# A change to a kernel

A Trainium2 kernel in raw Bass. Each change is traced through the code before it is run; then its result is given, and at the end why.

## The inputs

From the reference program:

~~~python
D_MODEL = 1024
BATCH = 1
SEQ = 512
DEPTH = 1
HEAD_DIM = 64
FOX_HEADS = 8
FOX_W = FOX_HEADS * HEAD_DIM
CONV_WIDTH = 512
CONV_K = 3
NSA_HEADS = 8
NSA_KV_GROUPS = 2
NSA_W = NSA_HEADS * HEAD_DIM
NSA_KV_W = NSA_KV_GROUPS * HEAD_DIM
CMP_LEN = 32
CMP_STRIDE = 16
SEL_LEN = 64
SEL_TOP = 16
WIN = 512
Q_BLOCK = 128
D_FF = 2816
FFN_CONV_K = 3
N_BRANCH = 3
EPS = 1e-6
NEG_INF = -1e30
FORCE_BONUS = 1e4
IN_SIZES = (D_MODEL, D_MODEL, D_MODEL,
            FOX_W, FOX_W, FOX_W, FOX_HEADS,
            CONV_WIDTH, CONV_WIDTH, CONV_WIDTH,
            NSA_W,
            NSA_KV_W, NSA_KV_W,
            NSA_KV_W, NSA_KV_W,
            NSA_KV_W, NSA_KV_W,
            NSA_HEADS * 3)
IN_DIM = sum(IN_SIZES)
FOX_F_OFFSET = 3 * D_MODEL + 3 * FOX_W
kernel_name = 'hybrid_fox_shortconv_nsa_block'
~~~

The reference program's inputs, by name, type and shape:

~~~text
x: float32 [1, 512, 1024]
norm_mix_g: float32 [1, 1024]
w_in: float32 [1, 1024, 7456]
b_in: float32 [1, 7456]
cmp_pe_k: float32 [1, 32, 64]
cmp_w1_k: float32 [1, 2048, 64]
cmp_w2_k: float32 [1, 64, 64]
cmp_pe_v: float32 [1, 32, 64]
cmp_w1_v: float32 [1, 2048, 64]
cmp_w2_v: float32 [1, 64, 64]
sc_conv_w: float32 [1, 3, 512]
w_br_a: float32 [1, 512, 1024]
w_br_b: float32 [1, 512, 1024]
w_br_c: float32 [1, 512, 1024]
w_o: float32 [1, 1024, 1024]
norm_ffn_g: float32 [1, 1024]
w_up: float32 [1, 1024, 5632]
ffn_conv_w: float32 [1, 3, 2816]
w_down: float32 [1, 2816, 1024]
norm_final_g: float32 [1024]
~~~

## The kernel

This version passes the check below. Parts that the changes do not touch are left out, as marked.

~~~python
import concourse.bass as bass
from concourse import mybir
from contextlib import ExitStack
D_MODEL = 1024
SEQ = 512
HEAD_DIM = 64
FOX_HEADS = 8
NSA_HEADS = 8
BR_W = 512
D_FF = 2816
CMP_LEN = 32
CMP_STRIDE = 16
EPS = 1e-6
NEG = -8e30
SCALE = HEAD_DIM ** -0.5
P128 = 128
KT = D_MODEL // P128
QT = SEQ // P128
FT = D_FF // P128
PAIRS = FOX_HEADS // 2
CH = KT * P128
O_GA, O_GB, O_GC = 0, D_MODEL, 2 * D_MODEL
O_FQ = 3 * D_MODEL
O_FK = O_FQ + BR_W
O_FV = O_FK + BR_W
O_FF = O_FV + BR_W
O_CB = O_FF + FOX_HEADS
O_CC = O_CB + BR_W
O_CX = O_CC + BR_W
O_NQ = O_CX + BR_W
O_KC = O_NQ + BR_W
O_VC, O_KS, O_VS, O_KW, O_VW = (O_KC + P128 * n for n in range(1, 6))
O_NG = O_VW + P128
C_GATE = 0
C_FQ, C_FK = 24, 28
C_CB, C_CC, C_CX = 32, 36, 40
# ... lines 37 to 43 left out
C_PEV = 3 * FT
# ... lines 45 to 65 left out
N_BLK = SEQ // CMP_STRIDE
CZ_W = 2 * N_BLK + 2
HALF_R = CMP_STRIDE // 2
P_LEN = [P128 * (i + 1) for i in range(QT)]
P_OFF = [0, 128, 384, 768]
P_ALL = sum(P_LEN)
T_LEN = [SEQ - P128 * j for j in range(QT)]
T_OFF = [0, 512, 1024, 896]
def hybrid_block(nc, x, norm_mix_g, w_in, b_in, cmp_pe_k, cmp_w1_k, cmp_w2_k, cmp_pe_v, cmp_w1_v,
                 cmp_w2_v, sc_conv_w, w_br_a, w_br_b, w_br_c, w_o, norm_ffn_g, w_up, ffn_conv_w,
                 w_down, norm_final_g, out):
    F = mybir.dt.float32
    R = mybir.dt.float32r
# ... lines 79 to 85 left out
    with ExitStack() as ctx:
        def sb(name, shape, dt=F, scope=ctx):
            return scope.enter_context(nc.sbuf_tensor(name, shape, dt))
        def sem(name):
            return ctx.enter_context(nc.semaphore(name))
        raw = sb("raw", [P128, 2, CH])
        w_hi = sb("w_hi", [P128, 2, CH], R)
        w_lo = sb("w_lo", [P128, 2, CH], R)
        with ExitStack() as s:
            y_out = sb("y_out", [P128, QT, D_MODEL], F, s)
            last_raw = sb("last_raw", [P128, D_MODEL], F, s)
            last_hi = sb("last_hi", [P128, D_MODEL], R, s)
            last_lo = sb("last_lo", [P128, D_MODEL], R, s)
        h_hi = sb("h_hi", [P128, KT, SEQ], R)
        h_lo = sb("h_lo", [P128, KT, SEQ], R)
        ident = sb("ident", [P128, P128])
        ones = sb("ones", [P128, P128])
        cols1 = sb("cols1", [P128, N_COLS1])
        cols2 = sb("cols2", [P128, N_COLS2])
# ... lines 105 to 118 left out
        br_hi = sb("br_hi", [P128, 2 * PAIRS, SEQ], R)
        br_lo = sb("br_lo", [P128, 2 * PAIRS, SEQ], R)
        att = ExitStack()
        q_hi = sb("q_hi", [P128, SEQ], R, att)
        q_lo = sb("q_lo", [P128, SEQ], R, att)
        nk_hi = sb("nk_hi", [P128, 4, SEQ], R, att)
        nk_lo = sb("nk_lo", [P128, 4, SEQ], R, att)
        vn = sb("vn", [P128, 2, 2, QT, P128], R, att)
# ... lines 127 to 134 left out
        pt_lo = sb("pt_lo", [P128, 2, P_ALL], R, att)
        pt_hi = sb("pt_hi", [P128, 2, P_ALL], R, att)
        mx2 = sb("mx2", [P128, 2, QT, 2], F, att)
        mx = sb("mx", [P128, 2, QT], F, att)
        neg_mx = sb("neg_mx", [P128, 2, QT], F, att)
        p_sum = sb("p_sum", [P128, 2, QT], F, att)
        p_inv = sb("p_inv", [P128, 2, QT], F, att)
# ... lines 142 to 157 stand in the diff
        hid_b = sb("hid_b", [HEAD_DIM, 2], F, att)
        hid_k = sb("hid_k", [HEAD_DIM, 2 * N_BLK], F, att)
        alibi = sb("alibi", [P128, 2, SEQ], F, att)
        pad_att = sb("pad_att", [P128, 16], F, att)
        with ExitStack() as s:
            fv_hi = sb("fv_hi", [P128, QT, BR_W], R, s)
            fv_lo = sb("fv_lo", [P128, QT, BR_W], R, s)
            vp = sb("vp", [P128, 2, QT, P128], R, s)
            k_hi = sb("k_hi", [P128, SEQ], R, s)
            k_lo = sb("k_lo", [P128, SEQ], R, s)
# ... lines 168 to 173 left out
            conv_u = sb("conv_u", [P128, SEQ], F, s)
            lg_t = sb("lg_t", [P128, QT, V2_W - V2_V], F, s)
            vb = sb("vb", [P128, BR_W + V2_W], F, s)
# ... lines 177 to 183 stand in the diff
            c_hi = sb("c_hi", [P128, PAIRS, SEQ], R, s)
            c_lo = sb("c_lo", [P128, PAIRS, SEQ], R, s)
            g_a = sb("g_a", [P128, SEQ], F, s)
# ... lines 187 to 189 left out
        att.close()
# ... lines 191 to 194 left out
        act_hi = sb("act_hi", [P128, FT, SEQ], R, ffn)
        act_lo = sb("act_lo", [P128, FT, SEQ], R, ffn)
# ... lines 197 to 204 left out
        S = [ctx.enter_context(nc.psum_tensor(f"s_bank{n}", [P128, SEQ], F)) for n in range(5)]
        O = ctx.enter_context(nc.psum_tensor("o_bank", [P128, SEQ], F))
        Z = [ctx.enter_context(nc.psum_tensor(f"z_bank{n}", [P128, SEQ], F)) for n in range(2)]
        banks = [*S, O, *Z]
# ... lines 209 to 218 left out
        consts = sem("consts")
# ... lines 220 to 233 left out
        vf_ready = sem("vf_ready"); vf_hi = sem("vf_hi"); vf_lo = sem("vf_lo")
        v2_ready = sem("v2_ready"); v2_hi = sem("v2_hi"); v2_lo = sem("v2_lo")
        q_hi_done = sem("q_hi_done"); k_hi_done = sem("k_hi_done"); nk_hi_done = sem("nk_hi_done")
# ... lines 237 to 243 stand in the diff
        exp_done = sem("exp_done")
        inv_ready = sem("inv_ready")
        normed = sem("normed")
# ... lines 247 to 254 left out
        gelu_done = sem("gelu_done")
        cmp_done = sem("cmp_done"); cmp_hi = sem("cmp_hi"); cmp_lo = sem("cmp_lo")
        c_scored = sem("c_scored"); c_step = sem("c_step"); c_exp = sem("c_exp")
        c_ready = sem("c_ready"); c_t = sem("c_t"); c_t_hi = sem("c_t_hi"); c_t_lo = sem("c_t_lo")
# ... lines 259 to 266 left out
        down_done = sem("down_done"); x2_turned = sem("x2_turned"); x2_kept = sem("x2_kept")
        last_loaded = sem("last_loaded"); last_hi_done = sem("last_hi_done"); last_lo_done = sem("last_lo_done")
        y_added = sem("y_added"); y_sqd = sem("y_sqd"); y_ms = sem("y_ms"); y_sqrt = sem("y_sqrt"); y_rs = sem("y_rs")
# ... lines 270 to 278 stand in the diff
            if b < 4:
                return tile[:, b // 2, SEQ * (b % 2):SEQ * (b % 2) + SEQ], S[b][:, :]
            return tile[:, :, 2 * SEQ:P_ALL], S[4][:, :].rearrange("p (a q) -> p a q", a=2)
# ... lines 282 to 285 left out
        def load_v2_part(queue, n, logits):
            k0, k1 = V2_K[n]
            to = raw[:, n % 2, 0:V2_W * (k1 - k0)].rearrange("p (k m) -> p k m", m=V2_W)
            if logits:
                cols, done = ((V2_V, O_FF, FOX_HEADS), (V2_V + FOX_HEADS, O_NG, 3 * NSA_HEADS)), lg_loaded[n]
            else:
                cols, done = ((0, O_VS, P128), (P128, O_VW, P128)), raw_loaded[n % 2]
            for c, o, m in cols:
                queue.dma_start(to[:, :, c:c + m], w_k[:, k0:k1, o:o + m]).then_inc(done, 16)
        @block.sync
        def _(sp):
# ... lines 297 to 301 left out
            def load8(n, slot, src, col):
                raw_free(n)
                for h in range(2):
                    sp.dma_start(view(slot, KT)[:, 4 * h:4 * h + 4, :],
                                 src[:, 4 * h:4 * h + 4, ds(col, P128)]).then_inc(raw_loaded[slot], 16)
            def load_nq(n, slot, t):
                raw_free(n)
                for g in range(2):
                    sp.dma_start(view(slot, KT)[:, :, 64 * g:64 * g + 64],
                                 w_k[:, :, ds(O_NQ + 256 * g + HEAD_DIM * t, HEAD_DIM)]).then_inc(raw_loaded[slot], 16)
# ... lines 312 to 318 left out
            rows = [(0, 32, b_in[O_GA:O_FV]), (C_CB, 12, b_in[O_CB:O_NQ]),
# ... lines 320 to 327 left out
            for c, n, src in rows:
                sp.dma_start(rows1[c:c + n, :], src.rearrange("(r m) -> r m", m=P128)).then_inc(rows_loaded, 16)
            for g in range(2):
                sp.dma_start(rows1[C_NQ:C_NQ + PAIRS, 64 * g:64 * g + 64],
                             b_in[O_NQ + 256 * g:O_NQ + 256 * g + 256].rearrange("(r m) -> r m", m=HEAD_DIM)) \
                    .then_inc(rows_loaded, 16)
            sp.dma_start(rows1[C_PEK:C_PEK + CMP_LEN, 0:HEAD_DIM], cmp_pe_k[0]).then_inc(rows_loaded, 16)
            sp.dma_start(rows2[C_PEV:C_PEV + CMP_LEN, 0:HEAD_DIM], cmp_pe_v[0]).then_inc(rows_loaded, 16)
            sp.dma_start(rows2[0:C_PEV, :], ffn_conv_w[0].rearrange("k (r m) -> (k r) m", m=P128)).then_inc(rows_loaded, 16)
# ... lines 337 to 434 left out
            sp.dma_start(g_out[:, :], norm_final_g.rearrange("(a n) -> a n", a=1).to_broadcast([P128, D_MODEL])).then_inc(g_loaded, 16)
            out_v = out[0].rearrange("(t p) n -> p t n", p=P128)
            for t in range(QT):
                for h, done in enumerate((y_low, y_high)):
                    sp.wait_ge(done, t + 1)
                    cols = slice(BR_W * h, BR_W * h + BR_W)
                    sp.dma_start(out_v[:, t, cols], y_out[:, t, cols]).then_inc(y_stored, 16)
            sp.wait_ge(y_stored, 32 * QT)
        @block.gpsimd
        def _(pool):
            def split_lo(slot, n, wide=CH):
                pool.wait_ge(hi_split, n + 1)
                pool.tensor_tensor(w_lo[:, slot, 0:wide], raw[:, slot, 0:wide], w_hi[:, slot, 0:wide].bitcast(F), ALU.subtract) \
                    .then_inc(lo_split, 1)
            pool.memset(rows1[:, HEAD_DIM:P128], 0.0).then_inc(rows_zero, 1)
            pool.memset(rows2[:, HEAD_DIM:P128], 0.0).then_inc(rows_zero, 1)
            pool.memset(ident[:, :], 0.0).then_inc(consts, 1)
            pool.memset(ones[:, :], 1.0).then_inc(consts, 1)
            pool.wait_ge(consts, 1)
            pool.affine_select(out=ident[:, :], in_=ident[:, :], compare_op=ALU.not_equal, fill=1.0,
                               base=0, pattern=[[-1, P128]], channel_multiplier=1).then_inc(consts, 1)
            pool.memset(tri[:, :], 0.0).then_inc(consts, 1)
            pool.memset(f_one[:, :], 1.0).then_inc(consts, 1)
            pool.memset(c_mask[:, :, :, :], 1.0).then_inc(consts, 1)
            pool.iota(c_bias[:, :, :, :], [[-P128, QT], [0, 2], [CMP_STRIDE, CMP_LEN]], base=CMP_LEN - 1,
                      channel_multiplier=-1, allow_small_or_imprecise_dtypes=True).then_inc(consts, 1)
            pool.wait_ge(consts, 7)
            pool.affine_select(out=tri[:, :], in_=tri[:, :], compare_op=ALU.is_ge, fill=NEG,
                               base=0, pattern=[[-1, P128]], channel_multiplier=1).then_inc(consts, 1)
            pool.affine_select(out=c_mask[:, :, :, :], in_=c_mask[:, :, :, :], compare_op=ALU.is_ge, fill=0.0,
                               base=1 - CMP_LEN, pattern=[[P128, QT], [0, 2], [-CMP_STRIDE, CMP_LEN]],
                               channel_multiplier=1).then_inc(consts, 1)
            for a in range(2):
                pool.tensor_scalar(c_bias[:, :, a, :], c_bias[:, :, a, :], 0.5 ** (1 + 4 * a), None, ALU.mult).then_inc(consts, 1)
            pool.wait_ge(consts, 11)
            pool.affine_select(out=c_bias[:, :, :, :], in_=c_bias[:, :, :, :], compare_op=ALU.is_ge, fill=4 * NEG,
# ... lines 471 to 480 stand in the diff
                split_lo_v2(n)
            for n in range(N_V2, N_FOX + 1):
                split_lo(n % 2, n)
            pool.wait_ge(consts, N_CONST)
            with pool.Fori(0, PAIRS) as i:
# ... lines 486 to 490 left out
                for a in range(2):
                    pool.tensor_tensor(f_diag[:, a, :, :], f_bias[:, a, :].rearrange("p (t m) -> p t m", m=P128),
                                       tri[:, :].rearrange("p (o m) -> p o m", o=1).to_broadcast([P128, QT, P128]), ALU.add) \
# ... lines 494 to 497 left out
                for lo, src in enumerate((fv_hi, fv_lo)):
# ... lines 499 to 518 left out
            pool.tensor_tensor(last_lo[:, :], last_raw[:, :], last_hi[:, :].bitcast(F), ALU.subtract).then_inc(last_lo_done, 1)
            split_lo(1, N_END - 1)
        @block.tensor
        def _(pe):
            def mm3(out, w, r, first, last):
                pe.matmul(out, w[0], r[0], start=first, stop=False)
                pe.matmul(out, w[0], r[1], start=False, stop=False)
                return pe.matmul(out, w[1], r[0], start=False, stop=last)
# ... lines 527 to 530 left out
            def project(slot, z, n, z_count, act=(h_hi, h_lo), ready=None):
                pe.wait_ge(z_free[z], z_count)
                pe.wait_ge(lo_split, n + 1)
                for k in range(KT):
                    if ready:
                        pe.wait_ge(ready, k + 1)
                    mm = mm3(Z[z][:, :], wt(slot, k), (act[0][:, k, :], act[1][:, k, :]), k == 0, k == KT - 1)
                mm.then_inc(tile_done, 1)
            def branch(slot, z, n, z_count, br, k0):
                pe.wait_ge(z_free[z], z_count)
                pe.wait_ge(lo_split, n + 1)
                for k in range(PAIRS):
# ... lines 543 to 567 stand in the diff
                        mm = pe.transpose(S[bank][:, col + P128 * (i - j):col + P128 * (i - j + 1)],
                                          p_f[:, a, P_OFF[i] + P128 * j:P_OFF[i] + P128 * (j + 1)], ident[:, :])
                    return mm
                for a in range(2):
                    pe.wait_ge(normed, 2 * pair + a + 1)
# ... lines 573 to 577 left out
            def product(v, pair, first, last):
                for b, tiles in enumerate((((0, 0),), ((0, 1), (0, 3)), ((1, 0),), ((1, 1), (1, 3)), ((0, 2), (1, 2)))):
                    pe.wait_ge(pt_lo_done, 5 * pair + b + 1 + 1)
                    for a, j in tiles:
                        o = T_OFF[j]
                        to = (O, S[0])[a][:, P128 * j:SEQ]
                        pe.matmul(to, v[:, a, j, :], pt_hi[:, a, o:o + T_LEN[j]], start=first[a] and j == 0, stop=False)
                        mm = pe.matmul(to, v[:, a, j, :], pt_lo[:, a, o:o + T_LEN[j]], start=False, stop=last[a] and j == 2)
                return mm
            for done in (pv_done, c_t):
                pe.sem_inc(done, 1)
            def x_tile(k, t):
                return pe.transpose(x_bank[k][:, P128 * t:P128 * t + P128], x_n[:, t, P128 * k:P128 * k + P128], ident[:, :])
            pe.wait_ge(consts, 3)
# ... lines 592 to 596 left out
            pe.transpose(Z[1][:, 0:N_COLS1], rows1[:, :], ident[0:N_COLS1, 0:N_COLS1])
            pe.transpose(Z[1][:, P128:P128 + N_COLS2], rows2[:, :], ident[0:N_COLS2, 0:N_COLS2]).then_inc(cols_t, 1)
# ... lines 599 to 603 left out
            for t in range(QT):
                mm = x_tile(KT - 1, t)
            mm.then_inc(x_t, 1)
            for n, (k0, k1) in enumerate(V2_K):
                pe.wait_ge(lo_split, n + 1)
                for k in range(k0, k1):
# ... lines 610 to 613 left out
                    for t in range(QT):
                        if k == 0:
                            pe.wait_ge(h_lo_done, t + 1)
                        toks = slice(P128 * t, P128 * t + P128)
                        mm = mm3(v2_bank[t][:, 0:V2_W], (h_hi[:, k, toks], h_lo[:, k, toks]), w, k == 0, k == KT - 1)
                mm.then_inc(tile_done, 1)
            for n in range(N_V2, N_FOX):
                pe.wait_ge(lo_split, n + 1)
                for kk in range(2):
                    k = 2 * (n - N_V2) + kk
                    w = [p[:, n % 2, BR_W * kk:BR_W * kk + BR_W] for p in (w_hi, w_lo)]
                    for t in range(QT):
                        if k == 0 and t == QT - 1:
                            pe.wait_ge(v2_ready, 1)
                        toks = slice(P128 * t, P128 * t + P128)
                        mm = mm3(S[t][:, :], (h_hi[:, k, toks], h_lo[:, k, toks]), w, k == 0, k == KT - 1)
                mm.then_inc(tile_done, 1)
                if n == N_V2:
                    pe.wait_ge(lg_ready, QT)
                    for t in range(QT):
                        mm = pe.transpose(Z[1][0:32, P128 * t:P128 * t + P128], lg_t[:, t, :], ident[:, :])
                    mm.then_inc(fg_t, 1)
# ... lines 636 to 656 left out
            for b in range(2):
                pe.wait_ge(cz_ready, 6 * b + 6)
                for r in range(HALF_R):
                    mm = pe.matmul(S[1 + b][:, 0:CZ_W], w1[:, b, r, :, :].rearrange("p h m -> p (h m)"), cz[:, b, r, :],
                                   start=(r == 0), stop=(r == HALF_R - 1))
                mm.then_inc(hid_done, 1)
            project(N_NSA % 2, 0, N_NSA, Z_NSA[0])
            pe.wait_ge(gelu_done, 1)
            for g in range(2):
# ... lines 666 to 674 stand in the diff
                z0, z1 = Z_NSA[0] + z, Z_NSA[1] + z
                if not first:
                    project(1, 0, n, z0)
                project(0, 1, n + 1, z1)
                pe.wait_ge(z_free[0], z0 + 1)
                pe.wait_ge(pt_lo_done, 5 * (PAIRS + 2 * i) + 1)
                pe.wait_ge(o_lo_done, PAIRS + i + 1)
                pe.wait_ge(cmp_lo, 3)
# ... lines 683 to 706 stand in the diff
                branch(1, 1, n + 6, z1 + 3, 0, 0)
                branch(1, 0, n + 6, z0 + 4, PAIRS, 4)
                transposes(PAIRS + 2 * i + 1)
# ... lines 710 to 715 left out
            for kind, m in MIX_ORDER:
# ... lines 717 to 719 left out
                else:
                    pe.wait_ge(lo_split, n + 1)
                    pe.wait_ge(o_lo_done, 2 * PAIRS + 1)
                    for mt in range(2):
                        pe.wait_ge(z_free[tau % 2], Z_MIX[tau % 2] + tau // 2)
                        for k in range(PAIRS):
                            mm = mm3(Z[tau % 2][:, :], wt(n % 2, k, 4, P128 * mt), (c_hi[:, k, :], c_lo[:, k, :]),
                                     k == 0, k == PAIRS - 1)
                        mm.then_inc(tile_done, 1)
# ... lines 729 to 731 left out
            for m in range(KT):
                if m >= 4:
                    pe.wait_ge(xr_copied, m - 3)
                for t in range(QT):
                    mm = pe.transpose(S[m % 4][:, P128 * t:P128 * t + P128], x_r[:, t, P128 * m:P128 * m + P128], ident[:, :])
                mm.then_inc(xr_t, 1)
# ... lines 738 to 741 left out
            pe.matmul(S[4][:, :], ones[:, :], x_acc[:, :], start=True, stop=True).then_inc(ss_done, 1)
            def turn_x2(h):
                for t in range(QT):
                    for m in range(4):
                        mm = pe.transpose(S[t][:, P128 * m:P128 * m + P128], x2[:, 4 * h + m, P128 * t:P128 * t + P128], ident[:, :])
                    mm.then_inc(x2_turned, 1)
# ... lines 748 to 755 left out
            def down(j, t, h, whi, wlo, first, last):
                toks, cols = slice(P128 * t, P128 * t + P128), slice(BR_W * h, BR_W * h + BR_W)
                return mm3(banks[2 * t + h][:, :], (act_hi[:, j, toks], act_lo[:, j, toks]), (whi[:, cols], wlo[:, cols]), first, last)
            pe.wait_ge(x2_kept, 2 * QT)
            for j in range(FT - 2):
# ... lines 761 to 763 left out
                for t in range(QT):
                    for h in range(2):
                        if j == 0 and t == QT - 1:
                            pe.wait_ge(z_free[h], Z_UP[h] + FT)
                        mm = down(j, t, h, w_hi[:, n % 2, :], w_lo[:, n % 2, :], j == 0, False)
# ... lines 769 to 778 left out
        def _(act):
# ... lines 780 to 830 left out
            act.activation(fg[:, :], Z[1][0:FOX_HEADS, :], ACT.Copy).then_inc(z_free[1], 1)
# ... lines 832 to 841 left out
            for t in range(QT):
                act.wait_ge(vf_ready, t + 1)
                act.activation(fv_hi[:, t, :], v_f[:, t, :], ACT.Copy).then_inc(vf_hi, 1)
            def gate_c(m, z, tiles):
                act.wait_ge(tile_done, tiles)
                act.activation(g_c[:, m, :], Z[z][:, :], ACT.Tanh, bias=half_b[:, 16 + m:17 + m], scale=0.5).then_inc(z_free[z], 1)
            def fox_q(i):
                act.wait_ge(tile_done, T_FOX + 6 * i + 1)
                evac_hi(q_hi[:, :], Z[0][:, :], q_hi_done, cols1[:, ds(C_FQ + i, 1)])
                split_hi_in_loop(1, 3 * i + 5, T_FOX + 6 * i + 1)
            def fox_pair(i, last):
# ... lines 853 to 868 left out
                act.activation(conv_u[:, :], conv_t[:, 2:SEQ + 2], ACT.Copy, scale=cols1[:, ds(C_SC + 8 + i, 1)]).then_inc(conv_w2, 1)
# ... lines 870 to 873 left out
                act.activation(br_hi[:, PAIRS + i, :], conv_c[:, :], ACT.Copy).then_inc(conv_hi, 1)
# ... lines 875 to 882 left out
                for a, acc in enumerate((O, S[0])):
                    rows = slice(64 * a, 64 * a + 64)
                    act.activation(br_hi[rows, i, :], acc[rows, :], ACT.Copy).then_inc(o_hi_done, 1)
            fox_q(0)
            with act.Fori(0, PAIRS - 1) as i:
                fox_pair(i, False)
            fox_pair(PAIRS - 1, True)
            gate_c(5, 1, T_CMP + 2)
# ... lines 891 to 897 stand in the diff
            act.activation(act_cell[:, 2:3], eps_c[:, :], ACT.Exp)
            def nsa_q(i):
                T, L = T_NSA + 10 * i, 4 * i + N_NSA // 2
                act.wait_ge(tile_done, T + 1)
                evac_hi(q_hi[:, :], Z[0][:, :], q_hi_done, cols1[:, ds(C_NQ + i, 1)])
# ... lines 903 to 913 stand in the diff
                if not first:
                    split_hi_in_loop(0, L + 2, T)
                    nsa_q(i)
                def tanh_gate(dst, z, col):
                    act.activation(dst, Z[z][:, :], ACT.Tanh, bias=half_b[:, col], scale=0.5).then_inc(z_free[z], 1)
# ... lines 919 to 924 left out
                act.wait_ge(c_step, 5 * i + 3)
                act.activation(c_p[:, :, :, :], c_p[:, :, :, :], ACT.Exp).then_inc(c_exp, 1)
                act.wait_ge(gb_used, 2 * i + 1)
                act.wait_ge(tile_done, T + 3)
                tanh_gate(g_b[:, :], 0, ds(8 + 2 * i, 1))
                split_hi_in_loop(1, L + 3, T + 3)
# ... lines 931 to 937 stand in the diff
                split_hi_in_loop(1, L + 4, T + 6)
                act.wait_ge(pv_s_done, i + 1)
                act.activation(o_s[:, :], S[0][:, :], ACT.Copy).then_inc(o_saved, 1)
# ... lines 941 to 951 left out
                act.activation(c_hi[0:64, i, :], O[0:64, :], ACT.Copy).then_inc(o_hi_done, 1)
                act.wait_ge(o_sum, 2 * i + 1)
                act.activation(c_hi[64:P128, i, :], o_s[64:P128, :], ACT.Copy).then_inc(o_hi_done, 1)
# ... lines 955 to 957 left out
            def mix_high(m):
                act.wait_ge(mix_done, m + 1)
                act.activation(br_hi[:, m, :], mix[:, m, :], ACT.Copy, scale=0.5).then_inc(mix_hi, 1)
# ... lines 961 to 976 left out
            for m in range(KT):
                split_hi((N_WO + m + 1) % 2, N_WO + m + 1, T_WO + m)
                act.wait_ge(xr_t, m + 1)
                act.activation(x2[:, m, :], S[m % 4][:, :], ACT.Copy).then_inc(xr_copied, 1)
                act.wait_ge(z_free[m % 2], Z_WO[m % 2] + m // 2 + 1)
                act.activation(h_hi[:, m, :], x2[:, m, :], ACT.Copy, scale=cols1[:, C_GFFN + m:C_GFFN + m + 1]).then_inc(xg_hi, 1)
            split_hi((N_UP + 1) % 2, N_UP + 1, T_UP)
            act.wait_ge(ss_done, 1)
            act.activation(rstd[:, :], S[4][:, :], ACT.Sqrt, bias=eps_c[:, :], scale=1.0 / D_MODEL).then_inc(rs_sqrt, 1)
            def keep_x2(h):
                for t in range(QT):
                    act.wait_ge(x2_turned, QT * h + t + 1)
                    act.activation(x2_t[:, t, BR_W * h:BR_W * h + BR_W], S[t][:, :], ACT.Copy).then_inc(x2_kept, 1)
# ... lines 990 to 1033 left out
        def _(dve):
# ... lines 1035 to 1046 left out
            def mask_tile(a, i, k0, k1, bias, top):
                bank, col, _ = score_at[a, i]
# ... lines 1049 to 1066 left out
            for t in range(QT):
# ... lines 1068 to 1071 left out
                for p in range(parts):
                    cols = slice(D_MODEL // parts * p, D_MODEL // parts * (p + 1))
# ... lines 1074 to 1099 left out
            dve.tensor_scalar(gates[:, :, :, :], lg_t[:, :, FOX_HEADS:].rearrange("p t (h b) -> p b h t", b=3),
                              0.5, 0.5, ALU.mult, ALU.add).then_inc(gates_ready, 1)
            dve.wait_ge(fe_step, 3)
            dve.scalar_tensor_tensor(fe[:, :], fg[:, :], 0.0, fe[:, :], ALU.min, ALU.subtract).then_inc(fe_step, 1)
            dve.wait_ge(consts, 5)
            dve.wait_ge(fe_step, 4)
            dve.tensor_tensor_scan(fe[:, :], f_one[:, :], fe[:, :], 0.0, ALU.mult, ALU.add).then_inc(fe_step, 1)
            dve.wait_ge(fe_step, 5)
            dve.tensor_scalar(fe[:, :], fe[:, :], -1.0 / SCALE, None, ALU.mult).then_inc(fe_step, 1)
            dve.wait_ge(tile_done, N_FOX)
            for t in range(QT):
                dve.tensor_tensor(v_f[:, t, :], S[t][:, :], vb[:, 0:BR_W], ALU.add).then_inc(vf_ready, 1)
            for t in range(QT):
                dve.wait_ge(vf_hi, t + 1)
                dve.tensor_tensor(fv_lo[:, t, :], v_f[:, t, :], fv_hi[:, t, :].bitcast(F), ALU.subtract).then_inc(vf_lo, 1)
            def fox_q_lo(i):
                dve.wait_ge(q_hi_done, i + 1)
                sub_lo(q_lo[:, :], Z[0][:, :], cols1[:, ds(C_FQ + i, 1)], q_hi[:, :], z_free[0])
            def fox_pair(i, last):
# ... lines 1119 to 1122 left out
                dve.wait_ge(consts, N_CONST)
# ... lines 1124 to 1133 left out
                dve.tensor_scalar(neg_mx[:, :, :], mx[:, :, :], -1.0, None, ALU.mult).then_inc(neg_ready, 1)
# ... lines 1135 to 1140 left out
                dve.scalar_tensor_tensor(conv_t[:, 2:SEQ + 2], Z[0][:, :], cols1[:, ds(C_CX + i, 1)], conv_c[:, :],
                                         ALU.add, ALU.mult).then_inc(z_free[0], 1)
# ... lines 1143 to 1145 left out
                for tap in (1, 0):
                    dve.scalar_tensor_tensor(conv_u[:, :], conv_t[:, tap:SEQ + tap], cols1[:, ds(C_SC + 4 * tap + i, 1)], conv_u[:, :],
                                             ALU.mult, ALU.add).then_inc(conv_step, 1)
                    dve.wait_ge(conv_step, 3 * i + 2 - tap + 1)
                dve.tensor_tensor(conv_c[:, :], conv_u[:, :], conv_b[:, :], ALU.mult).then_inc(conv_step, 1)
# ... lines 1151 to 1153 left out
                dve.tensor_tensor(br_lo[:, PAIRS + i, :], conv_c[:, :], br_hi[:, PAIRS + i, :].bitcast(F), ALU.subtract).then_inc(conv_lo, 1)
                pt_low(i)
                if not last:
                    fox_q_lo(i + 1)
# ... lines 1158 to 1163 stand in the diff
                    dve.tensor_tensor(br_lo[rows, i, :], acc[rows, :], br_hi[rows, i, :].bitcast(F), ALU.subtract).then_inc(o_mid, 1)
                for a, (acc, rows, others) in enumerate(halves):
                    dve.wait_ge(o_mid, 2 * i + a + 1)
                    op = dve.tensor_tensor(br_lo[rows, i, :], acc[others, :], br_lo[rows, i, :].bitcast(F), ALU.add)
                op.then_inc(o_lo_done, 1)
            def group_rows(b, pe_col, pe_cols):
                for s in range(2):
                    to = slice(64 * s, 64 * s + 64)
                    for g in range(2):
                        rows = slice(64 * g, 64 * g + 64)
                        hi, lo = (t[rows, b, :].bitcast(F).rearrange("p (c s r) -> p s r c", s=2, r=HALF_R)[:, s, :, :] for t in (nk_hi, nk_lo))
                        dve.tensor_tensor(cz[to, b, :, N_BLK * g:N_BLK * g + N_BLK], hi, lo, ALU.add).then_inc(cz_ready, 1)
                    dve.tensor_copy(cz[to, b, :, 2 * N_BLK:CZ_W],
                                    pe_cols[0:64, pe_col:pe_col + CMP_LEN].rearrange("p (h s r) -> p s r h", h=2, s=2)[:, s, :, :]) \
                        .then_inc(cz_ready, 1)
            fox_q_lo(0)
# ... lines 1180 to 1186 stand in the diff
            for b in range(2):
                dve.wait_ge(hid_done, b + 1)
                dve.tensor_copy(hid_s[:, b, :], S[1 + b][64:P128, 0:CZ_W]).then_inc(hid_ready, 1)
            for b in range(2):
                dve.wait_ge(hid_ready, b + 1)
# ... lines 1192 to 1202 stand in the diff
                z0, z1 = Z_NSA[0] + 5 * i, Z_NSA[1] + 5 * i
                def softmax_scores(pair):
                    for a, t in score_at:
                        wait_scores(pair, a, t)
                        op = mask_tile(a, t, 0, P_LEN[t], alibi[:, a, SEQ - P_LEN[t]:SEQ], mx[:, a, t:t + 1])
                    op.then_inc(masked, 1)
                    dve.wait_ge(masked, pair + 1 + 1)
                    dve.tensor_scalar(neg_mx[:, :, :], mx[:, :, :], -1.0, None, ALU.mult).then_inc(neg_ready, 1)
                def gated_norm(pair, br):
                    for a in range(2):
                        invert(pair, a)
                        dve.wait_ge(inv_ready, 4 * pair - 2 * PAIRS + 2 * a + 1)
                        g = gates[:, br, 4 * a:4 * a + 4, :][:, ds(i, 1), :].rearrange("p h t -> p (h t)")
                        dve.tensor_tensor(p_inv[:, a, :], p_inv[:, a, :], g, ALU.mult).then_inc(inv_ready, 1)
                        dve.wait_ge(inv_ready, 4 * pair - 2 * PAIRS + 2 * a + 2)
                        normalise(a)
                dve.wait_ge(q_hi_done, PAIRS + i + 1)
                sub_lo(q_lo[:, :], Z[0][:, :], cols1[:, ds(C_NQ + i, 1)], q_hi[:, :], z_free[0])
                softmax_scores(PAIRS + 2 * i)
                flat = "p t a c -> p (t a) c"
# ... lines 1223 to 1230 stand in the diff
                dve.tensor_tensor(cp, cp, c_mx[:, :, :].rearrange("p t (a o) -> p (t a) o", o=1).to_broadcast([P128, 2 * QT, CMP_LEN]),
                                  ALU.subtract).then_inc(c_step, 1)
                gated_norm(PAIRS + 2 * i, 1)
                dve.wait_ge(c_exp, i + 1)
                dve.tensor_reduce(c_sum[:, :, :].rearrange("p t a -> p (t a)"), cp, AX.X, ALU.add).then_inc(c_red, 1)
                dve.wait_ge(c_red, 4 * i + 1)
                dve.reciprocal(c_sum[:, :, :], c_sum[:, :, :]).then_inc(c_red, 1)
                dve.wait_ge(c_red, 4 * i + 2)
                dve.tensor_tensor(c_sum[:, :, :], c_sum[:, :, :],
                                  gates[:, 0, :, :].rearrange("p (a h) t -> p h t a", a=2)[:, ds(i, 1), :, :]
# ... lines 1241 to 1248 stand in the diff
                    dve.scalar_tensor_tensor(mix[:, m, :], g_a[:, :], 1.0, Z[1][:, :], ALU.add, ALU.mult).then_inc(z_free[1], 1)
                    dve.wait_ge(z_free[0], z_b)
                    dve.wait_ge(tile_done, t + 2)
                    dve.scalar_tensor_tensor(g_b[:, :], g_b[:, :], 1.0, Z[0][:, :], ALU.add, ALU.mult).then_inc(z_free[0], 1)
                    dve.wait_ge(z_free[1], z_a + 1)
                    dve.wait_ge(z_free[0], z_b + 1)
                    dve.tensor_tensor(mix[:, m, :], mix[:, m, :], g_b[:, :], ALU.add).then_inc(gb_used, 1)
# ... lines 1256 to 1262 stand in the diff
                dve.tensor_scalar(alibi[:, :, :], alibi[:, :, :], 0.5, None, ALU.mult).then_inc(c_step, 1)
                dve.tensor_scalar(c_bias[:, :, :, :], c_bias[:, :, :, :], 0.5, None, ALU.mult).then_inc(c_step, 1)
                dve.wait_ge(c_step, 5 * i + 5)
# ... lines 1266 to 1268 left out
                top, low = slice(0, 64), slice(64, P128)
                dve.wait_ge(pv_done, PAIRS + i + 1 + 1)
                dve.wait_ge(o_saved, i + 1)
                dve.tensor_tensor(o_s[low, :], S[0][low, :], o_s[low, :], ALU.add).then_inc(o_sum, 1)
                dve.tensor_tensor(o_t[low, :], S[0][top, :], o_s[top, :], ALU.add).then_inc(o_sum, 1)
                dve.wait_ge(o_hi_done, 2 * PAIRS + 2 * i + 1)
                dve.tensor_tensor(c_lo[top, i, :], O[top, :], c_hi[top, i, :].bitcast(F), ALU.subtract).then_inc(o_mid, 1)
                dve.wait_ge(o_hi_done, 2 * PAIRS + 2 * i + 2)
                dve.tensor_tensor(c_lo[low, i, :], o_s[low, :], c_hi[low, i, :].bitcast(F), ALU.subtract).then_inc(o_mid, 1)
                dve.wait_ge(o_mid, 2 * PAIRS + 2 * i + 1)
                dve.tensor_tensor(c_lo[top, i, :], O[low, :], c_lo[top, i, :].bitcast(F), ALU.add)
                dve.wait_ge(o_mid, 2 * PAIRS + 2 * i + 2)
                dve.wait_ge(o_sum, 2 * i + 2)
                dve.tensor_tensor(c_lo[low, i, :], o_t[low, :], c_lo[low, i, :].bitcast(F), ALU.add).then_inc(o_lo_done, 1)
            tau = 0
            for kind, m in MIX_ORDER:
# ... lines 1285 to 1287 left out
                for mt in (m, m + 1):
# ... lines 1289 to 1292 left out
                    dve.scalar_tensor_tensor(g, g, 1.0, Z[z][:, :], ALU.add, ALU.mult).then_inc(z_free[z], 1)
                    dve.wait_ge(z_free[z], Z_MIX[z] + tau // 2 + 1)
                    dve.tensor_tensor(mix[:, mt, :], mix[:, mt, :], g, ALU.add).then_inc(mix_done, 1)
                    tau += 1
                for mt in (m, m + 1):
                    dve.wait_ge(mix_hi, mt + 1)
                    dve.scalar_tensor_tensor(br_lo[:, mt, :], mix[:, mt, :], 0.5, br_hi[:, mt, :].bitcast(F),
                                             ALU.mult, ALU.subtract).then_inc(mix_lo, 1)
            for m in range(KT):
# ... lines 1302 to 1304 left out
                dve.tensor_tensor(x2[:, m, :], Z[z][:, :], x2[:, m, :], ALU.add).then_inc(z_free[z], 1)
                dve.wait_ge(z_free[z], Z_WO[z] + m // 2 + 1)
                dve.wait_ge(xg_hi, m + 1)
                dve.scalar_tensor_tensor(h_lo[:, m, :], x2[:, m, :], cols1[:, C_GFFN + m:C_GFFN + m + 1], h_hi[:, m, :].bitcast(F),
                                         ALU.mult, ALU.subtract).then_inc(xg_lo, 1)
# ... lines 1310 to 1312 left out
                dve.tensor_tensor(sq[:, :], x2[:, m, :], x2[:, m, :], ALU.mult).then_inc(sq_done if m else acc_done, 1)
                if m:
                    dve.wait_ge(sq_done, m)
                    dve.tensor_tensor(x_acc[:, :], x_acc[:, :], x_sq[:, :], ALU.add).then_inc(acc_done, 1)
# ... lines 1317 to 1339 left out
            def add_residual(t, h):
                cols = slice(BR_W * h, BR_W * h + BR_W)
# ... lines 1342 to 1379 left out
~~~

## The check

Each version is built for the chip and then run in the instruction-level simulator with its race detector on. The run must end, and the outputs must be finite and agree with the reference within bounds. A version can fail by a data race, a semaphore race, a deadlock, NaN or inf, wrong values, a read of memory that it has not written, or a refusal by the build. The simulator fills memory that was never written with NaN and refuses most reads of bytes that still belong to an earlier tile.

## Change 1, to the kernel above

~~~diff
--- before.py
+++ after.py
@@ -142,16 +142,15 @@
         gates = sb("gates", [P128, 3, NSA_HEADS, QT], F, att)
         c_bias = sb("c_bias", [P128, QT, 2, CMP_LEN], F, att)
         c_mask = sb("c_mask", [P128, QT, 2, CMP_LEN], F, att)
-        c_pad = sb("c_pad", [P128, QT + 1, 2, CMP_LEN], F, att)
-        c_p = c_pad[:, 0:QT, :, :]
+        c_p = sb("c_p", [P128, QT, 2, CMP_LEN], F, att)
+        c_d = sb("c_d", [P128, QT, 2, 2 * CMP_LEN], F, att)
         c_mx = sb("c_mx", [P128, QT, 2], F, att)
         c_sum = sb("c_sum", [P128, QT, 2], F, att)
         pad_c = sb("pad_c", [P128, 32], F, att)
-        c_pt_hi = sb("c_pt_hi", [64, SEQ], R, att)
-        c_pt_lo = sb("c_pt_lo", [64, SEQ], R, att)
-        kc_hi = sb("kc_hi", [P128, 2 * N_BLK], R, att)
-        kc_lo = sb("kc_lo", [P128, 2 * N_BLK], R, att)
-        vc = sb("vc", [64, P128], R, att)
+        c_pt = sb("c_pt", [P128, SEQ], R, att)
+        kc = sb("kc", [P128, 2, 2 * N_BLK], R, att)
+        kc_hi, kc_lo = kc[:, 0, :], kc[:, 1, :]
+        vc = sb("vc", [P128, 2, P128], R, att)
         cz = sb("cz", [P128, 2, HALF_R, CZ_W], F, att)
         hid_s = sb("hid_s", [HEAD_DIM, 2, CZ_W], F, att)
         hid_t = sb("hid_t", [HEAD_DIM, 2, 2 * N_BLK], F, att)
@@ -177,7 +176,7 @@
             w1 = sb("w1", [P128, 2, HALF_R, 2, HEAD_DIM], F, s)
             w2k = sb("w2k", [HEAD_DIM, 2, P128], F, s)
             w2v = sb("w2v", [HEAD_DIM, HEAD_DIM], F, s)
-            hid_v = sb("hid_v", [HEAD_DIM, 2, 2 * N_BLK], F, s)
+            hid_v = sb("hid_v", [HEAD_DIM, 2, 2, 2 * N_BLK], F, s)
         with ExitStack() as s:
             g_c = sb("g_c", [P128, KT, SEQ], F, s)
             mix = sb("mix", [P128, KT, SEQ], F, s)
@@ -237,7 +236,7 @@
         vpad = sem("vpad"); diag_ready = sem("diag_ready")
         conv_t_done = sem("conv_t_done"); conv_w2 = sem("conv_w2"); conv_step = sem("conv_step")
         conv_hi = sem("conv_hi"); conv_lo = sem("conv_lo")
-        a1_scored = sem("a1_scored")
+        half_scored = sem("half_scored")
         scored = sem("scored")
         masked = sem("masked")
         neg_ready = sem("neg_ready")
@@ -270,9 +269,9 @@
         g_loaded = sem("g_loaded")
         y_gained = sem("y_gained"); y_low = sem("y_low"); y_high = sem("y_high"); y_stored = sem("y_stored")
         neg_pre = sem("neg_pre")
-        c_red = sem("c_red")
+        c_red = sem("c_red"); c_half = sem("c_half")
         eps_ready = sem("eps_ready")
-        N_CONST = 17
+        N_CONST = 16
         x_bank = [S[4], O, Z[0], S[3], S[0], S[1], S[2], Z[1]]
         v2_bank = x_bank[0:QT]
         def pt_part(tile, b):
@@ -471,10 +470,9 @@
                                base=1 - CMP_LEN, pattern=[[P128, QT], [0, 2], [-CMP_STRIDE, CMP_LEN]],
                                channel_multiplier=1).then_inc(consts, 1)
             pool.memset(mx2[:, :, :, :], -3e38).then_inc(consts, 1)
-            pool.memset(c_pad[:, QT:QT + 1, :, :], 0.0).then_inc(consts, 1)
             pool.memset(conv_t[:, 0:2], 0.0).then_inc(consts, 1)
             pool.memset(w2k[:, :, :], 0.0).then_inc(consts, 1)
-            pool.memset(hid_v[:, :, :], 0.0).then_inc(consts, 1)
+            pool.memset(hid_v[:, :, :, :], 0.0).then_inc(consts, 1)
             def split_lo_v2(n):
                 split_lo(n % 2, n, V2_W * (V2_K[n][1] - V2_K[n][0]))
             for n in range(N_V2):
@@ -543,25 +541,35 @@
                     mm = mm3(Z[z][:, :], wt(slot, k0 + k), (br_hi[:, br + k, :], br_lo[:, br + k, :]), k == 0, k == PAIRS - 1)
                 mm.then_inc(tile_done, 1)
             def scores(kh, kl, pair, saved=None):
-                def qk(heads, i, place):
+                def qk(tiles, done=scored):
                     for part in range(3):
-                        for a in heads:
+                        for a, i, place in tiles:
                             rows, toks = slice(64 * a, 64 * a + 64), slice(P128 * i, P128 * i + P128)
-                            bank, col = place[a]
+                            bank, col = place
                             mm = pe.matmul(S[bank][:, col:col + P_LEN[i]], (q_hi, q_hi, q_lo)[part][rows, toks],
                                            (kh, kl, kh)[part][rows, 0:P_LEN[i]], start=(part == 0), stop=(part == 2))
                             if part == 2 and i != 2:
-                                mm.then_inc(a1_scored if heads == (0,) else scored, 1)
+                                mm.then_inc(done if i == 1 else scored, 1)
+                t3 = ((0, 3, (4, 0)), (1, 3, (2, 0)))
+                t2 = ((0, 2, (1, 0)), (1, 2, (3, 0)))
+                t1 = ((0, 1, (0, 0)), (1, 1, (0, P_LEN[1])))
+                t0 = ((0, 0, (1, P_LEN[2])), (1, 0, (3, P_LEN[2])))
                 if saved is None:
-                    qk((0,), 1, {0: (0, 0)})
-                qk((0, 1), 3, {0: (4, 0), 1: (2, 0)})
-                qk((0, 1), 2, {0: (1, 0), 1: (3, 0)})
-                if saved is not None:
+                    qk(t1[:1], half_scored)
+                    qk(t3)
+                    qk(t2)
+                    qk(t0)
+                    pe.wait_ge(half_scored, pair + 1)
+                    qk(t1[1:])
+                else:
+                    qk(t3)
+                    qk(t2[:1])
                     pe.wait_ge(o_saved, saved)
-                    qk((0,), 1, {0: (0, 0)})
-                qk((0, 1), 0, {0: (1, P_LEN[2]), 1: (3, P_LEN[2])})
-                pe.wait_ge(a1_scored, pair + 1)
-                qk((1,), 1, {1: (0, P_LEN[1])})
+                    qk(t1[1:], half_scored)
+                    qk(t0[:1])
+                    qk(t2[1:])
+                    pe.wait_ge(half_scored, pair + 1)
+                    qk((t0[1], t1[0]))
             def transposes(pair):
                 def pt(a, j, bank, col):
                     for i in range(j, QT):
@@ -666,9 +674,9 @@
                 mm = pe.matmul(S[4][:, N_BLK * g:N_BLK * g + N_BLK], w2k[:, g, :], hid_k[:, N_BLK * g:N_BLK * g + N_BLK],
                                start=True, stop=True)
             mm.then_inc(cmp_done, 1)
-            pe.wait_ge(gelu_done, 3)
+            pe.wait_ge(gelu_done, 5)
             for g in range(2):
-                mm = pe.matmul(O[0:64, 64 * g:64 * g + 64], hid_v[:, g, :], w2v[:, :], start=True, stop=True)
+                mm = pe.matmul(O[:, 64 * g:64 * g + 64], hid_v[:, g, :, :].rearrange("p d c -> p (d c)"), w2v[:, :], start=True, stop=True)
             mm.then_inc(cmp_done, 1)
             def nsa_pair(i, first):
                 n, z = N_NSA + 8 * i, 5 * i
@@ -683,24 +691,22 @@
                 scores(nk_hi[:, 2, :], nk_lo[:, 2, :], PAIRS + 2 * i)
                 for t in range(QT):
                     toks = slice(P128 * t, P128 * t + P128)
-                    mm = mm3(O[:, 64 * t:64 * t + 64], (q_hi[:, toks], q_lo[:, toks]), (kc_hi[:, :], kc_lo[:, :]), True, True)
+                    pe.matmul(O[:, P128 * t:P128 * t + P128], q_hi[:, toks], kc[:, :, :].rearrange("p s c -> p (s c)"), start=True, stop=False)
+                    mm = pe.matmul(O[:, P128 * t:P128 * t + 64], q_lo[:, toks], kc_hi, start=False, stop=True)
                 mm.then_inc(c_scored, 1)
                 project(1, 0, n + 2, z0 + 1)
                 branch(0, 1, n + 3, z1 + 1, 0, 0)
                 branch(0, 0, n + 3, z0 + 2, PAIRS, 4)
                 transposes(PAIRS + 2 * i)
                 pe.wait_ge(consts, N_CONST)
-                pe.wait_ge(c_ready, i + 1)
+                pe.wait_ge(c_ready, 2 * i + 2)
                 for t in range(QT):
-                    mm = pe.transpose(O[:, P128 * t:P128 * t + P128],
-                                      c_pad[:, t:t + 2, :, :].rearrange("p t a c -> p (t a c)"), ident[:, :])
+                    mm = pe.transpose(O[:, P128 * t:P128 * t + P128], c_d[:, t, :, :].rearrange("p d c -> p (d c)"), ident[:, :])
                 mm.then_inc(c_t, 1)
                 project(1, 1, n + 4, z1 + 2)
                 pe.wait_ge(c_t_lo, i + 1)
-                for part, c_pt in enumerate((c_pt_hi, c_pt_lo)):
-                    for a, to in enumerate((O, S[0])):
-                        rows = slice(32 * a, 32 * a + 32)
-                        pe.matmul(to[:, :], vc[rows, :], c_pt[rows, :], start=part == 0, stop=False)
+                for a, to in enumerate((O, S[0])):
+                    pe.matmul(to[:, :], vc[:, a, :], c_pt[:, :], start=True, stop=False)
                 product(vn[:, 0, :, :, :], PAIRS + 2 * i, (False, False), (False, True)).then_inc(pv_s_done, 1)
                 scores(nk_hi[:, 3, :], nk_lo[:, 3, :], PAIRS + 2 * i + 1, i + 1)
                 project(0, 0, n + 5, z0 + 3)
@@ -891,7 +897,8 @@
             split_hi((N_NSA + 1) % 2, N_NSA + 1, T_NSA)
             act.activation(act_cell[:, 1:2], eps_c[:, :], ACT.Gelu_apprx_tanh)
             for b, dst in enumerate(([(hid_k[:, :], slice(0, 2 * N_BLK))],
-                                     [(hid_v[:, g, N_BLK * g:N_BLK * g + N_BLK], slice(N_BLK * g, N_BLK * g + N_BLK)) for g in range(2)])):
+                                     [(hid_v[:, g, d, N_BLK * g:N_BLK * g + N_BLK], slice(N_BLK * g, N_BLK * g + N_BLK))
+                                      for g in range(2) for d in range(2)])):
                 act.wait_ge(hid_sum, 2 * b + 2)
                 for d, cols in dst:
                     act.activation(d, hid_t[:, b, cols], ACT.Gelu_apprx_tanh, bias=hid_b[:, b:b + 1]).then_inc(gelu_done, 1)
@@ -903,11 +910,11 @@
                 split_hi_in_loop(1, L + 2, T + 1)
             nsa_q(0)
             act.wait_ge(cmp_done, 1)
-            act.activation(kc_hi[:, :], S[4][:, 0:2 * N_BLK], ACT.Copy).then_inc(cmp_hi, 1)
+            act.activation(kc_hi, S[4][:, 0:2 * N_BLK], ACT.Copy).then_inc(cmp_hi, 1)
             act.wait_ge(cmp_done, 2)
             for a in range(2):
-                rows, cols = slice(32 * a, 32 * a + 32), slice(64 * a, 64 * a + 64)
-                act.activation(vc[rows, cols], O[rows, cols], ACT.Copy).then_inc(cmp_hi, 1)
+                cols = slice(64 * a, 64 * a + 64)
+                act.activation(vc[:, a, cols], O[:, cols], ACT.Copy).then_inc(cmp_hi, 1)
             def nsa_pair(i, first):
                 T, L = T_NSA + 10 * i, 4 * i + N_NSA // 2
                 z0, z1 = Z_NSA[0] + 5 * i, Z_NSA[1] + 5 * i
@@ -931,7 +938,7 @@
                 split_hi_in_loop(0, L + 4, T + 5)
                 pt_high(PAIRS + 2 * i)
                 act.wait_ge(c_t, i + 1 + 1)
-                act.activation(c_pt_hi[:, :], O[0:64, :], ACT.Copy).then_inc(c_t_hi, 1)
+                act.activation(c_pt[:, :], O[:, :], ACT.Copy).then_inc(c_t_hi, 1)
                 act.wait_ge(z_free[1], z1 + 2)
                 act.wait_ge(tile_done, T + 6)
                 tanh_gate(g_a[:, :], 1, ds(2 * i + 1, 1))
@@ -1158,6 +1165,7 @@
                 else:
                     dve.wait_ge(z_free[1], Z_CMP[1])
                     group_rows(0, C_PEK, cols1)
+                    group_rows(1, C_PEV, cols2)
                 halves = ((O, slice(0, 64), slice(64, P128)), (S[0], slice(64, P128), slice(0, 64)))
                 for a, (acc, rows, others) in enumerate(halves):
                     dve.wait_ge(o_hi_done, 2 * i + a + 1)
@@ -1180,7 +1188,6 @@
             with dve.Fori(0, PAIRS - 1) as i:
                 fox_pair(i, False)
             fox_pair(PAIRS - 1, True)
-            group_rows(1, C_PEV, cols2)
             dve.wait_ge(alibi_ready, 3)
             for a in range(2):
                 dve.tensor_scalar(alibi[:, a, :], alibi[:, a, :], 0.5 ** (1 + 4 * a) / SCALE, None, ALU.mult).then_inc(alibi_scaled, 1)
@@ -1192,11 +1199,11 @@
                 dve.tensor_tensor(hid_t[:, b, :], S[1 + b][0:64, 0:2 * N_BLK], hid_s[:, b, 1:2 * N_BLK + 1], ALU.add).then_inc(hid_sum, 1)
                 dve.tensor_tensor(hid_b[:, b:b + 1], S[1 + b][0:64, 2 * N_BLK:2 * N_BLK + 1], hid_s[:, b, 2 * N_BLK + 1:CZ_W], ALU.add).then_inc(hid_sum, 1)
             dve.wait_ge(cmp_hi, 1)
-            dve.tensor_tensor(kc_lo[:, :], S[4][:, 0:2 * N_BLK], kc_hi[:, :].bitcast(F), ALU.subtract).then_inc(cmp_lo, 1)
+            dve.tensor_tensor(kc_lo, S[4][:, 0:2 * N_BLK], kc_hi.bitcast(F), ALU.subtract).then_inc(cmp_lo, 1)
             for a in range(2):
-                rows, cols, others = slice(32 * a, 32 * a + 32), slice(64 * a, 64 * a + 64), slice(64 - 64 * a, P128 - 64 * a)
-                dve.wait_ge(cmp_hi, 2 + a)
-                dve.tensor_tensor(vc[rows, others], O[rows, cols], vc[rows, cols].bitcast(F), ALU.subtract).then_inc(cmp_lo, 1)
+                cols, others = slice(64 * a, 64 * a + 64), slice(64 - 64 * a, P128 - 64 * a)
+                dve.wait_ge(cmp_hi, 3)
+                dve.tensor_tensor(vc[:, a, others], O[:, cols], vc[:, a, cols].bitcast(F), ALU.subtract).then_inc(cmp_lo, 1)
             dve.wait_ge(alibi_scaled, 2)
             with dve.Fori(0, PAIRS) as i:
                 T = T_NSA + 10 * i
@@ -1223,8 +1230,12 @@
                 cp = c_p[:, :, :, :].rearrange(flat)
                 dve.wait_ge(c_t, i + 1)
                 dve.wait_ge(c_scored, i + 1)
-                dve.scalar_tensor_tensor(c_p[:, :, :, :].rearrange("p t a c -> p (t a c)"), O[:, 0:256], SCALE,
-                                         c_bias[:, :, :, :].rearrange("p t a c -> p (t a c)"), ALU.mult, ALU.add).then_inc(c_step, 1)
+                c_o = O[:, :].rearrange("p (t s c) -> p s t c", s=2, c=2 * N_BLK)
+                cp_t = c_p[:, :, :, :].rearrange("p t a c -> p t (a c)")
+                dve.scalar_tensor_tensor(cp_t, c_o[:, 1, :, :], SCALE, c_bias[:, :, :, :].rearrange("p t a c -> p t (a c)"),
+                                         ALU.mult, ALU.add).then_inc(c_half, 1)
+                dve.wait_ge(c_half, i + 1)
+                dve.scalar_tensor_tensor(cp_t, c_o[:, 0, :, :], SCALE, cp_t, ALU.mult, ALU.add).then_inc(c_step, 1)
                 dve.wait_ge(c_step, 5 * i + 1)
                 dve.tensor_reduce(c_mx[:, :, :].rearrange("p t a -> p (t a)"), cp, AX.X, ALU.max).then_inc(c_step, 1)
                 dve.wait_ge(c_step, 5 * i + 2)
@@ -1241,8 +1252,10 @@
                                   .rearrange("p h t a -> p (h t) a"), ALU.mult).then_inc(c_red, 1)
                 dve.tensor_tensor(cp, cp, c_mask[:, :, :, :].rearrange(flat), ALU.mult).then_inc(c_red, 1)
                 dve.wait_ge(c_red, 4 * i + 4)
-                dve.tensor_tensor(cp, cp, c_sum[:, :, :].rearrange("p t (a o) -> p (t a) o", o=1).to_broadcast([P128, 2 * QT, CMP_LEN]),
-                                  ALU.mult).then_inc(c_ready, 1)
+                for d in range(2):
+                    dve.tensor_tensor(c_d[:, :, d, :].rearrange("p t (a c) -> p t a c", a=2), c_p[:, :, :, :],
+                                      c_sum[:, :, :].rearrange("p t (a o) -> p t a o", o=1).to_broadcast([P128, QT, 2, CMP_LEN]),
+                                      ALU.mult).then_inc(c_ready, 1)
                 def gated(m, t, z_a, z_b):
                     dve.wait_ge(z_free[1], z_a)
                     dve.wait_ge(tile_done, t + 1)
@@ -1256,7 +1269,8 @@
                 gated(2 * i, T + 3, z1 + 1, z0 + 2)
                 pt_low(PAIRS + 2 * i)
                 dve.wait_ge(c_t_hi, i + 1)
-                dve.tensor_tensor(c_pt_lo[:, :], O[0:64, :], c_pt_hi[:, :].bitcast(F), ALU.subtract).then_inc(c_t_lo, 1)
+                low = slice(64, P128)
+                dve.tensor_tensor(c_pt[low, :], O[low, :], c_pt[low, :].bitcast(F), ALU.subtract).then_inc(c_t_lo, 1)
                 dve.wait_ge(pv_s_done, i + 1)
                 softmax_scores(PAIRS + 2 * i + 1)
                 dve.wait_ge(masked, PAIRS + 2 * i + 2 + 1)
~~~

### Trace

1. The diff, hunk by hunk.
 - Tiles: `c_pad` goes; `c_p` becomes its own tile; `c_d` [128,4,2,64] is new; `c_pt_hi/lo` [64,512] become `c_pt` [128,512]; `kc_hi/kc_lo` become halves of `kc`; `vc` becomes [128,2,128].
 - `hid_v` becomes [64,2,2,64].
 - Semaphores: `a1_scored` becomes `half_scored`; `c_half` is added; `N_CONST` goes 17 to 16.
 - Pool: the `c_pad` memset goes; the `hid_v` memset gains a dimension.
 - PE `scores`: new tile lists and a new order for the `saved` case, banks S[0..4].
 - PE compress: `gelu_done` 3 to 5, output O[:, 64g..] on 128 rows.
 - PE nsa: compressed scores in O with two matmuls per t; `c_ready` 2i+2; transposes from `c_d`; two full-K `vc` matmuls.
 - ACT: four gelus into `hid_v`, `kc_hi`, `vc`, and `c_pt` copied on 128 rows.
 - DVE: `group_rows(1)` moves into the last `fox_pair`; `kc_lo` and `vc` low parts; scores in two steps; two writes of `c_d`; `c_pt` low half in place.

2. Constants count. `consts` receives ident 1, ones 2, ident select 3, tri 4, f_one 5, c_mask 6, iota 7, tri select 8, c_mask select 9, two c_bias scalings 10 and 11, c_bias select 12, mx2 13, conv_t 14, w2k 15, hid_v 16. `N_CONST = 16` matches, so `pool.wait_ge(consts, N_CONST)` can be met. The literal waits 1, 3, 5, 7, 11 lie before the removed memset.

3. Space. In att: c_pad 1280 becomes 1024 + 2048 (+1792); c_pt 4096 becomes 2048 (-2048); kc is unchanged; vc 512 becomes 1024 (+512). Net +256 bytes per partition. The inner scope gains 512 for `hid_v`. The total cannot be formed, because the tile lines are partly left out. Aliasing with the later scope: `hid_v` is last read by the PE compress matmuls, ahead of every nsa matmul. The gates g_a and g_b wait for `tile_done` of nsa projections issued after that, and PE completes in program order. Exact offsets stay unseen.

4. `scores`, first form (fox and nsa first pair). `qk(t1[:1], half_scored)` writes head 0, i=1 to bank 0 and raises half_scored once. t3 raises `scored` twice, t2 none, t0 twice, then t1[1:] once through the default `done`. That is five per pair, as in the old order (3,3,0,0,1). Banks: t3 in 4 and 2, t2 in 1 and 3, t0 in 1 and 3 beside t2 of the same head, t1 in 0.

5. `scores`, saved form. Sequence: (0,3) bank 4 and (1,3) bank 2 give scored 1, 2; (0,2) bank 1; wait o_saved; (1,1) bank 0 gives half_scored; (0,0) bank 1 gives scored 3; (1,2) bank 3; wait half_scored; (1,0) bank 3 gives 4; (0,1) bank 0 gives 5.
 Does a DVE reader find its tile unfinished? `wait_scores` is left out, but `a1_scored` no longer exists and no unseen line was altered, so in the passing code it could rely on `scored` alone. Its counts imply bank 4 at 1, bank 2 at 2, bank 1 at 3 with (0,0), bank 3 at 4 with (1,0), bank 0 at 5. In the new order (0,2) precedes 3, (1,2) precedes 4, and both bank 0 tiles are done by 5. Matmuls finish in program order, so every count holds.

6. Row tiles. Heads 0 and 1 use rows 0:64 and 64:128, which are different row tiles; the Trainium skill's PSUM page says these must not write one bank × quadrant together. Only bank 0 is shared across heads, and `pe.wait_ge(half_scored, pair + 1)` stands between the two writers. Trips: fox pairs give 1..4; nsa i=0 has pairs 4 and 5, waits 5 and 6; i=3 ends with pair 11, wait 12. One increment per pair meets each. Bank 0 is also read by ACT into `o_s`; `o_saved` precedes t1[1:], the first bank 0 write, and t1[0] comes later still. Within the final `qk`, the interleaved tiles use banks 3 and 0, so accumulation bits are not crossed. Closed.

7. Compressed keys and values. gelu_done: one for hid_k, then g×d = 4, total 5, matching the wait. Each `hid_v[:, g, d, 32g:32g+32]` is filled; the rest stays zero from the memset. lhsT `hid_v[:, g]` is [64,128], output rows 64d+c; only rows of group g are nonzero. O[:, 0:64] and O[:, 64:128] are both fully written.
 Rows 64:128 of O are a new write there. Could the last fox `acc[others, :]` read still be under way? That DVE read precedes the `hid_s` copies and `hid_sum` in DVE's FIFO, which ACT's gelu awaits, which PE awaits. Ordered.

8. `vc`. ACT writes hi into cols 64a of `vc[:, a]`, DVE writes lo into the other 64. All 128 columns have a writer. The DVE reads wait `cmp_hi` 3, meaning both ACT reads of O are finished; this matters because ACT and DVE now touch all quadrants of one bank. PE waits `cmp_lo` 3 (one kc, two vc). Good.

9. Compressed scores. For t, q_hi × [kc_hi|kc_lo] fills O[:,128t..+128] with start=True; q_lo × kc_hi adds to the first 64 columns where bits are set. The next t clears bits only; the finished data remain, and nothing later accumulates on them. Columns 64..127 are not written by the matmul with stop=True; the PSUM page says `last_mm` has no observable effect on hardware, which speaks for the chip only. DVE reads s=1 with bias into c_p, waits c_half i+1 (one per trip), adds s=0. The sum is hi·hi + hi·lo + lo·hi, as the three products before. One PSUM input per instruction, which that page requires.

10. `c_d`. c_red waits are unchanged: 4i+4 includes the mask product. Two tensor_tensor ops write d=0 and d=1, each with three free dims, within the 3-D pattern limit for tensor_tensor; shapes [128,4,2,32] agree. c_ready rises by 2: trip 0 waits 2, trip 3 waits 8. Rewriting c_p and c_d on the next trip follows `dve.wait_ge(c_t, i + 1)`; with the preliminary increment, trip 1 needs 2, i.e. trip 0's transposes done. Those came after c_ready, so after both c_p reads.

11. PV. The transpose gives rows 64d+32a+c, [128,128] from a fully written c_d. ACT copies 128 rows into c_pt; DVE replaces rows 64:128 with O minus hi, after c_t_hi, in place element by element, all operands at partition 64. Rows 0:64 hold hi and 64:128 lo; vc repeats v over both, zero for the other head. Thus `vc[:, a].T @ c_pt` equals (hi+lo)·v with v hi and lo in separate output halves, as before. start=True sets bits for all 512 columns on 128 partitions, so `product` accumulates. PE waits c_t_lo, behind pt_low in the DVE queue, so S[0] and O have been read. The ACT rewrite of c_pt on the next trip follows later transposes, hence the earlier PV matmuls.

12. `group_rows(1)` moved. It reads nk_hi/lo[:,1] and cols2. Between its old and new places stand only the printed o_hi_done and o_mid lines, which write br_lo, not nk or cols2, so no nk write is skipped. The wait on z_free[1] at Z_CMP[1] still stands ahead. Could the old place have owed its ordering to o_hi_done? The nk writers are left out; no printed line suggests it. cz_ready still goes 6 then 12, and the move awaits nothing new, so no cycle.

13. Forecast: no failing access found. The riskiest new access is the reordered saved scores with bank 0 shared by two row tiles; `pe.wait_ge(half_scored, pair + 1)` and `pe.wait_ge(o_saved, saved)` close it. Remaining doubt is in unseen tile offsets, the total space and the nk order.

Verdict before the run: it passes the check (chance of passing: 85 in 100).

### Result

The version passed the check. It also gave the right result on a Trainium2 chip.

## Why change 1 passed

A near version failed with a data race:

~~~text
PsumBankConflict: PSUM bank conflict (core 0): DVE READ(o_bank) and the earlier Activation READ(o_bank) both use PSUM bank 5, partitions 0-31, and nothing orders them: the earlier instruction is Activation instruction #169 and engine DVE is only synchronized with Activation instructions through #168.
Prior Instruction I-3679 : ACT Activation out=[dt.float32r@vc_set+192:[[256, 128], [1, 64]]] in=[dt.float32@o_bank_set+64:[[512, 128], [1, 64]], 0, 1, 0] func=ActivationFunctionType.Copy  update:S[cmp_hi]++1
[cut]
~~~

From that version to this one:

~~~diff
--- before.py
+++ after.py
@@ -1203,5 +1203,5 @@
             for a in range(2):
                 cols, others = slice(64 * a, 64 * a + 64), slice(64 - 64 * a, P128 - 64 * a)
-                dve.wait_ge(cmp_hi, 2 + a)
+                dve.wait_ge(cmp_hi, 3)
                 dve.tensor_tensor(vc[:, a, others], O[:, cols], vc[:, a, cols].bitcast(F), ALU.subtract).then_inc(cmp_lo, 1)
             dve.wait_ge(alibi_scaled, 2)
~~~

The place most easily broken is bank `O` while `vc` is filled. After the change both ACT copies read `O[:, cols]` on all 128 partitions, and the DVE subtractions read the same bank on the same partitions. The Trainium skill's PSUM page counts two engines in one bank and 32-partition quadrant as a collision, reads against reads and disjoint columns included. `cmp_hi` is raised once for `kc_hi` and once per `vc` copy, so `dve.wait_ge(cmp_hi, 3)` holds DVE until both ACT reads are over.

The near version waited `2 + a`. At a = 0 the value 2 covers only the first `vc` copy. The message agrees: DVE is synchronized through Activation #168, and #169 writes `vc` at +192 from `o_bank` at +64, which is the a = 1 copy. The DVE instruction is cut from the message; it is likely the a = 0 subtraction.

In the kernel before the change `2 + a` was safe because `rows` was `slice(32 * a, 32 * a + 32)`: the a = 0 subtraction read partitions 0-31 while the a = 1 copy read 32-63, different quadrants. Full-height operands removed that separation and the wait of 3 replaces it. The deciding rule comes from the message and the PSUM page.

The trace in hindsight. Step 8 decided it: three `cmp_hi` increments, a wait for 3, and the reason that ACT and DVE now touch every quadrant of one bank. The last step ranks the reordered scores in bank 0 as riskiest; the near run shows the `vc` reads of `O` were at least as exposed. Recounted and sound: `consts` 16, `gelu_done` 5, five `scored` per pair, `half_scored` up to 12, `c_ready` 8, space +256 and +512 bytes. Step 3 is false on one point: `project(N_NSA % 2, 0, N_NSA, Z_NSA[0])` is issued before the compress matmuls that read `hid_v`, so these are not ahead of every nsa matmul; the printed gate waits, `T + 3` and `T + 6`, are for projections issued after them, so its ordering for those gates stands. Steps 3, 5 and 12 rested on left-out lines: tile offsets, `wait_scores` and the `nk` writers. The result settles those doubts for this version in the simulator, and the stated chip run gave the right result.

To carry over. When a change widens PSUM operands from one quadrant per step to all partitions, recheck each semaphore count between two engines reading that bank: a wait for the matching step no longer suffices if the other engine's next step reads the same bank and quadrants.
